# A change to a kernel

A Trainium2 kernel in Tile. Each change is traced through the code before it is run; then its result is given, and at the end why.

## The inputs

From the reference program:

~~~python
D_MODEL = 1024
BATCH = 1
SEQ = 256
DEPTH = 2
HEAD_DIM = 64
Q_BLOCK = 128
NSA_HEADS = 8
NSA_KV_HEADS = 2
CMP_LEN = 32
CMP_STRIDE = 16
CMP_HIDDEN = 256
SLC_LEN = 64
SLC_TOPN = 16
NSA_WINDOW = 512
FORCE_SCORE = 1e4
SB_HEADS = 4
SWA_HEADS = 4
SWA_KV_HEADS = 2
SWA_WINDOW = 128
NUM_BUCKETS = 32
MAX_DISTANCE = 128
N_BIAS_HEADS = NSA_HEADS + SWA_HEADS
D_FF = 2816
NORM_EPS = 1e-6
NEG_INF = -1e30
N_BRANCHES = 3
SPLIT_SIZES = (
    NSA_HEADS * HEAD_DIM,
    NSA_KV_HEADS * HEAD_DIM, NSA_KV_HEADS * HEAD_DIM,
    NSA_KV_HEADS * HEAD_DIM, NSA_KV_HEADS * HEAD_DIM,
    NSA_KV_HEADS * HEAD_DIM, NSA_KV_HEADS * HEAD_DIM,
    3 * NSA_HEADS,
    SB_HEADS * HEAD_DIM, SB_HEADS * HEAD_DIM, SB_HEADS * HEAD_DIM,
    SWA_HEADS * HEAD_DIM, SWA_KV_HEADS * HEAD_DIM, SWA_KV_HEADS * HEAD_DIM,
    N_BRANCHES * D_MODEL,
)
D_IN = sum(SPLIT_SIZES)
SPLIT_POINTS = tuple(int(p) for p in np.cumsum(SPLIT_SIZES)[:-1])
CHUNK = 64
N_MEM = 256
D_MIX = D_MODEL
def setup_inputs(seed=0):
    out = dict(first_inputs(seed))
    for name, value in second_inputs(seed + 1).items():
        if name != "x":
            out[name + "_2"] = value
    return out
def setup_inputs(seed=0):
    import zlib
    import numpy as np
    out = dict(_drawn_inputs(seed))
    spreads = {}
    factors = {'nsa_q_norm': 5.378,
     'nsa_k_norm': 4.363,
     'swa_q_norm': 8.0,
     'swa_k_norm': 3.403,
     'swa_sinks': 3.377,
     'gla_norm_g_2': 8.0,
     'b_s_2': 3.865,
     'sgu_ln_g_2': 5.336,
     'sgu_ln_b_2': 6.545,
     'b_router_2': 3.273}
    for name, (base, spread) in spreads.items():
        noise = np.random.default_rng([zlib.crc32(name.encode()), seed]).standard_normal(out[name].shape)
        drawn = base * np.exp(spread * noise) if base else spread * noise
        out[name] = __import__('jax').numpy.asarray(drawn.astype(out[name].dtype))
    for name, factor in factors.items():
        out[name] = (out[name] * factor).astype(out[name].dtype)
    return out
~~~

## The kernel

This version passes the check below. Parts that the changes do not touch are left out, as marked.

~~~python
import math
from contextlib import ExitStack, contextmanager
import numpy as np
import concourse.bass as bass
import concourse.tile as tile
from concourse import mybir
from concourse._compat import with_exitstack
FT = mybir.dt.float32
FR = mybir.dt.float32r
I32 = mybir.dt.int32
AF = mybir.ActivationFunctionType
OP = mybir.AluOpType
AX = mybir.AxisListType
PSUM = bass.MemoryType.PSUM
P = 128
S = 256
D = 1024
F = 2816
KD = D // P
# ... lines 20 to 25 left out
TB = ('tp', 'tp'), ('tp', 'mm'), ('tp', 'tp')
GW = 2,
# ... lines 28 to 30 left out
HU, HD, WB = 0, 2, 9
ROOMS = 13, 7
LS = 4, 1
# ... lines 34 to 41 left out
CUTS = [512, 256, 512, 512, 512, 512]
# ... lines 43 to 66 left out
):
# ... lines 68 to 70 left out
    active, queue, urgent = [], [], []
    def spawn(g, first=False):
        if next(g, active) is not active:
            active.append(g)
            if first:
                urgent.append(g)
        return g
    def tick(n=1, split=1):
        for _ in range(n):
            for g in list(active):
                if next(g, active) is active:
                    active.remove(g)
            if queue and not any(g in active for g in queue[0][0]):
                spawn(queue.pop(0)[1])
            pump(split, any(g in active for g in urgent))
    def finish(*gs):
        while any(g in active or any(g is q for _, q in queue) for g in gs):
            tick(split=0)
    def wait(n=0):
        for _ in range(n):
            yield
    consts = ctx.enter_context(tc.tile_pool(name="consts", bufs=1))
    act = ctx.enter_context(tc.tile_pool(name="act", bufs=2))
    ps = ctx.enter_context(tc.tile_pool(name="ps", bufs=2, space=PSUM))
# ... lines 95 to 113 left out
    def banks(**n):
        with tc.tile_pool(name="pt", bufs=1, space=PSUM, reuse_waits="tile") as pool:
            other_banks.update({tag: (pool, bufs) for tag, bufs in n.items()})
            yield
    def bank(tag):
        pool, bufs = other_banks.get(tag, (ps, 2))
# ... lines 120 to 124 left out
    def columns(c0, n, pool, *loads):
        rows = pool.tile([n, P], FT, name=f"rows{c0}") if pool else t2()[:n, :P]
        for r0, f0, t in loads:
            nc.sync.dma_start(rows[r0:r0 + t.shape[0], f0:f0 + t.shape[1]], t)
        def put():
            pt = bank("mm")[:, :n]
            nc.tensor.transpose(pt, rows, ident[:n, :n])
            nc.vector.tensor_copy(col[:, c0:c0 + n], pt)
# ... lines 133 to 142 left out
    def stream(raw_slots, unit_bufs, requests):
        with tc.tile_pool(name="w", bufs=1, reuse_waits="tile") as wp:
            units, asked = [], []
            for w, c0, n, *pool in requests:
# ... lines 147 to 149 left out
                asked.append((len(units), -(-kt // per) * len(ws), per, kt, n, len(ws)))
                for i, k0 in enumerate(range(0, kt, per)):
                    for m in ws:
                        units.append((m, c0, n, k0, min(per, kt - k0), bool(pool) and i % 4 in pool[0],
                                      isinstance(w, tuple)))
            now.update(room=unit_bufs, units=units, asked=asked, loads=[], parts=[], half=[], closed=0, open=0, busy=[])
# ... lines 156 to 160 left out
            assert not asked and now["closed"] == len(units)
    free, held, retired = [], [], []
    wanted = [0]
    def give(taken):
        for s in taken:
            if s not in retired:
                (held if s[2] and len(held) < wanted[0] else free).append(s)
    def hold(n):
        wanted[0] += n
        mine = [s for s in free if s[2]][:wanted[0] - len(held)]
        for s in mine:
            free.remove(s)
        held.extend(mine)
    def take(n, have=0):
        hold(n - have)
        while len(held) < n:
            before = len(now["parts"]), len(now["half"])
            pump()
            assert (len(now["parts"]), len(now["half"])) != before, "no room"
        wanted[0] -= n
        return [held.pop(0) for _ in range(n)]
# ... lines 182 to 190 left out
    def retire(mine):
        retired.extend(mine)
        free[:] = [s for s in free if s not in mine]
    def wanted_spare():
        ahead = now["units"][now["closed"]:max(len(now["loads"]), AHEAD)]
        return 2 * (min(now["room"], sum(not whole for *_, whole in ahead)) - now["open"])
    def used(*rooms):
        for s in rooms:
            if s[2] and s not in retired and len(now["spare"]) < wanted_spare():
                now["spare"].append(s)
            else:
                give([s])
    def load_ahead(upto=None):
        units, loads, spare = now["units"], now["loads"], now["spare"]
        while spare and len(spare) > wanted_spare():
# ... lines 206 to 214 stand in the diff
        units, parts, half = now["units"], now["parts"], now["half"]
        def second():
            if half:
                _, r, hi, lo, eng, at = half.pop()
                eng.tensor_sub(lo, r, hi.bitcast(FT))
                now["busy"].remove(at)
                used(at)
        load_ahead()
        while len(parts) < len(units) and (most > 0 if upto is None else len(parts) <= upto):
            *_, on_pool, whole = units[len(parts)]
            if len(parts) == len(now["loads"]):
                assert upto is None, "no room"
                break
            if whole:
                parts.append(None)
                continue
            if upto is None and any(whole for *_, whole in units[now["closed"]:len(parts)]):
                break
            if len(now["spare"]) < 2 + 2 * (upto is None):
                assert upto is None, "no room"
                break
            if hurry and not on_pool:
                return
            second()
            r, at = now["loads"][len(parts)]
            m, n = r.shape[1:]
            mine = [now["spare"].pop(0) for _ in range(2)]
            hi, lo = (block(at2, [UNIT], FR, t)[:, :m * n].rearrange("p (k n) -> p k n", n=n)
                      for at2, t in zip(mine, ("whi", "wlo")))
            nc.scalar.activation(hi, r, AF.Copy)
            half.append((len(parts), r, hi, lo, nc.gpsimd if on_pool else nc.vector, at))
            parts.append((hi, lo, mine))
            now["open"] += 1
            most -= 1
            load_ahead()
        if upto is None and most > 0 and not hurry or upto is not None and half and half[0][0] == upto:
            second()
    class Taken:
# ... lines 253 to 256 left out
        def unit(self, u):
            if u >= len(now["parts"]) or any(u == h[0] for h in now["half"]):
                pump(upto=u)
            return now["parts"][u] and now["parts"][u][:2]
        def __call__(self, k, j=None):
            hi, lo = (t[:, k % self.per] for t in self.unit(self.first + k // self.per))
            return (hi, lo) if j is None else (hi[:, j * 512:(j + 1) * 512], lo[:, j * 512:(j + 1) * 512])
        def whole(self, k, i=0):
            u = self.first + k // self.per * self.of + i
            self.unit(u)
            return now["loads"][u][0][:, k % self.per]
        def close(self, n=None):
            for _ in range(n or self.count):
                u = now["closed"]
                now["closed"] += 1
                if now["units"][u][-1]:
                    at = now["loads"][u][1]
# ... lines 274 to 283 left out
        def __init__(self, tiles, by_half=False):
# ... lines 285 to 296 left out
    def linear(xt, done, tag=None, halves=None):
# ... lines 298 to 301 left out
        for h, u in order:
            if halves and u == 0:
                finish(*halves[h])
# ... lines 305 to 310 left out
            tick()
    def out_product(yt, renew, upper, lower, hurry=False):
        o = [[bank(ACC[h]) for _ in range(2)] for h in range(NH)]
        gs = [[], []]
        for i, before in enumerate((upper, lower)):
            Ws = [Taken(), Taken()]
            for h in range(NH):
                finish(*before[h])
                for j, W in enumerate(Ws):
                    for u in range(W.count):
# ... lines 321 to 324 left out
                        if i and u == W.count - 1:
                            gs[h].append(spawn(renew(h, j, o[h][j]), hurry))
                        tick()
        return gs
# ... lines 329 to 332 left out
        tp = bank(tag).rearrange("p (k t) -> p k t", t=P)
# ... lines 334 to 336 left out
    def put4(dst, tp, scale=1.0, cols=None):
        xh, xl = dst
        if cols is None:
            nc.scalar.activation(xh, tp, AF.Copy, scale=scale)
            nc.vector.scalar_tensor_tensor(xl, tp, scale, xh.bitcast(FT), op0=OP.mult, op1=OP.subtract)
            return
        for k in range(4):
            nc.scalar.activation(xh[:, k], tp[:, k], AF.Copy, scale=cols[:, k:k + 1])
# ... lines 345 to 347 left out
    def renew_rms(h, j, c0, xt, rs, update=None):
        xs = x[h][j]
        if update:
            update(xs)
# ... lines 352 to 356 left out
        tp = transpose4(lambda k: xs[:, k * P:(k + 1) * P])
        yield
        put4(xt.four(h, 4 * j), tp, cols=col[:, c0 + 4 * j:c0 + 4 * j + 4])
        nc.scalar.activation(t2(), xs, AF.Square, accum_out=rs[h][:, j:j + 1])
# ... lines 361 to 366 left out
    def start_rms(c0):
        xt, rs = pair(), [None, None]
        return xt, rs, lambda h, j, update=None: renew_rms(h, j, c0, xt, rs, update)
    def first_norm(c0):
        xt, rs = pair(), [None, None]
        def turned(h, *tags):
            tps = [transpose4(lambda k: x[h][j][:, k * P:(k + 1) * P], tags[j]) for j in range(2)]
            yield
            c = [col[:, c0 + 4 * j:c0 + 4 * j + 4] for j in range(2)]
            hi, lo = zip(*(xt.four(h, 4 * j) for j in range(2)))
            for j in range(2):
                if h == j == 0:
                    for k in range(4):
                        nc.scalar.activation(hi[j][:, k], tps[j][:, k], AF.Copy, scale=c[j][:, k:k + 1])
                else:
                    nc.vector.tensor_mul(hi[j], tps[j], c[j][:, :, None].to_broadcast([P, 4, P]))
            yield from wait(FN[h])
            for j in range(2):
                for k in range(4):
                    nc.vector.scalar_tensor_tensor(lo[j][:, k], tps[j][:, k], c[j][:, k:k + 1], hi[j][:, k].bitcast(FT),
# ... lines 387 to 395 left out
        def second_half():
            yield from wait(FN[2])
            yield from turned(1, *ACC)
        g = turned(0, "tp", "tp")
        next(g)
        spawn(g)
        spawn(second_half())
        return xt, rs
    def gated(xt, ready, chunks, scale, factor, last=True, renew=None, between={}, up="tp"):
        ys = []
        def into(tag, halves, hooks, done):
            W = Taken()
            o = [bank(tag)[:, :W.n] for _ in range(NH)]
            if halves == "start":
                for i, parts in enumerate(((0, 0), (0, 1), (1, 0))):
                    for h in range(NH):
                        finish(*ready[h])
                        for u in range(W.count):
                            for k in W.ks(u):
                                nc.tensor.matmul(o[h], xt.at(h, k)[parts[0]], W(k)[parts[1]], start=i == k == 0,
                                                 stop=i == 2 and k == KD - 1)
                            if i == 2 and h:
                                W.close(1)
                            if i == 2 and u == W.count - 1:
                                done(h, o[h])
                            tick()
                return
            order = [(h, u) for h in range(NH) for u in range(W.count)] if halves else \
                [(h, u) for u in range(W.count) for h in range(NH)]
            for i, (h, u) in enumerate(order):
                for k in W.ks(u):
                    mm3(o[h], *xt.at(h, k), *W(k), k == 0, k == KD - 1)
                if h:
                    W.close(1)
                if u == W.count - 1:
                    done(h, o[h])
                tick()
                for at, f in hooks:
                    if at == i + 1:
                        f()
        def turned(h, u, n):
# ... lines 437 to 442 left out
            nc.scalar.activation(uh[:, :nf], tp[:, :nf], AF.Copy)
            nc.vector.tensor_sub(ul[:, :nf], tp[:, :nf], uh[:, :nf].bitcast(FT))
            return uh, ul
        def down(c, ut):
            W = Taken()
            if not ys:
                ys.extend([bank(ACC[h]) for _ in range(2)] for h in range(NH))
            for f in range(W.kt):
                for h in range(NH):
# ... lines 452 to 455 left out
                    tick()
        def last_down(c, ut, gs):
            W = Taken()
            if not ys:
                ys.extend([bank(ACC[h]) for _ in range(2)] for h in range(NH))
            for h in range(NH):
                for j in range(2):
                    for f in range(W.kt):
# ... lines 464 to 468 left out
                        if f == W.kt - 1 and renew:
                            gs[h].append(spawn(renew(h, j, ys[h][j])))
                        if f % 2:
                            tick()
        ut, u, gs, late = {}, [None, None], [[], []], [None] * 3
        for c in range(chunks):
            if c in between:
                between[c]()
# ... lines 477 to 486 left out
            into("mm", "start" if c == 0 else None, hooks, silu)
# ... lines 488 to 491 left out
            if c < chunks - 1:
                into(up, None, [], product)
            else:
                cnt = 8 * n // UNIT
                into(up, "up", [(cnt + max(1, cnt // 2), lambda: ut.update({0: turned(0, ss[0], n)}))], product)
                late[1:] = [ss[1], n]
            u = ss
        last_down(chunks - 1, ut, gs)
        return ys, gs
    def ffn(xt, rs, ready, start, between={}):
        nxt = start()
        r = lambda h: rs[h][:, 0:1]
        def renew(h, j, y):
            return nxt[-1](h, j, lambda xs: nc.vector.scalar_tensor_tensor(xs, y, 0.5, xs, op0=OP.mult, op1=OP.add))
        _, gs = gated(xt, ready, len(CUTS), r, r, renew=renew, between=between)
        return (*nxt[:-1], gs)
    def mixing_constants(fb, tmp):
# ... lines 509 to 522 left out
        turn = tmp.tile([P, P], FT, name="turn")
        turned = tmp.tile([P, 3, 4, S], FT, name="turned")
        puts = []
        def load():
            puts.extend(other_columns(tmp))
# ... lines 528 to 588 left out
    def mixing(l, cs, xt, rs, ready, start):
        nbias, tri, nones, dmul, dadd, rowm, sums, mine, nsink, pcp = cs
        nxt = start()
        with tc.tile_pool(name=f"mix{l}", bufs=1, reuse_waits="tile") as mp:
# ... lines 593 to 597 left out
            def headnorm(t, n, nr=1):
# ... lines 599 to 604 left out
                yield from wait(2)
# ... lines 606 to 609 left out
                yield from wait(2)
# ... lines 611 to 674 left out
            def post_D(p, h):
                t = natural(p, h, t2())
                yield from wait(3)
# ... lines 678 to 693 left out
            def blocks(c, into, *after):
# ... lines 695 to 704 left out
                yield from wait(2)
# ... lines 706 to 963 left out
            def products(post, tag=None, halves=None):
                gs = []
# ... lines 966 to 991 left out
            def merge(j):
                Ws = [Taken() for _ in range(3)]
                for h in range(NH):
                    m = merged[j, h] = mp.tile([P, 512], FT, name="m", tag="pr" if j == 0 else "m", bufs=3 - j)
                    for b, W in enumerate(Ws):
                        k0 = (0, 4, 6)[b]
# ... lines 998 to 1021 left out
            turns = []
# ... lines 1023 to 1028 left out
            gs = out_product(yt, renew, turns, turns)
# ... lines 1030 to 1041 left out
    def renew_plain(h, j, xt, update=None):
        xs = x[h][j]
# ... lines 1044 to 1047 left out
        tp = transpose4(lambda k: xs[:, k * P:(k + 1) * P])
# ... lines 1049 to 1054 left out
    def spread(pool, src, name, bufs=1):
# ... lines 1056 to 1060 left out
    def renew_norm(h, j, c0, rows, stats, xt, y, whole):
# ... lines 1062 to 1077 left out
        yield from wait(2)
        for i, (xs, y) in enumerate(zip(x[h], stats[h][1])):
# ... lines 1080 to 1095 left out
        yield from wait(TWS[c0 // 8 % 3])
# ... lines 1097 to 1100 left out
    def norm_rows(rows, l, i):
        while row_rooms or len(held) < 2:
            yield
        row_rooms.append(take(2, 2))
        for r, t in zip(row_rooms[0], (ln_g, ln_b)):
            rows.append(block(r, [D], name="rows"))
            nc.sync.dma_start(rows[-1], bass.AP(tensor=t.tensor, offset=t[l, i].offset, ap=[[0, P], [1, D]]))
    def start_norm(l, i, transposed=True, whole=False):
        rows = []
        hold(2)
        spawn(norm_rows(rows, l, i))
        xt = pair() if transposed else None
        stats = [None, None]
        def renew(h, j, y):
            return renew_norm(h, j, 8 * (3 * l + i), rows, stats, xt, y, whole)
        return xt, renew
    def new_memory(have=0):
        mine = take(4, have)
        return Parts([block(r, [4, S], FR, "mem") for r in mine]), mine
    def memory(memT, tag, have, *waits, apart=False):
        mine = take(2, have)
# ... lines 1122 to 1125 left out
        yield from wait(*waits)
# ... lines 1127 to 1135 left out
    def turned(moving, dst, j, tags, scale=1.0, late=False):
        W = Taken()
        ps4 = [None] * 4
        for u, f in [(u, 2 * i + f) for i in range(2) for u in range(W.count) for f in range(2)] if late else \
# ... lines 1140 to 1142 left out
                for k in W.ks(u):
# ... lines 1144 to 1147 left out
                    nc.tensor.matmul(ps4[f], wl, mh, start=False, stop=k == KD - 1)
                if f == 3:
                    W.close(1)
                if u == W.count - 1:
                    nc.scalar.activation(dst[j][:, f], ps4[f], AF.Copy, scale=scale)
                if f % 2:
                    tick()
    def memory_keys(memT, late=False):
        mine = take(2, 2)
        KT = [block(r, [4, S], name="KT") for r in mine]
        for j in range(2):
            turned(memT, KT, j, ("mm", "mm", "accA", "accA"), late=late and j == 0)
# ... lines 1160 to 1165 left out
    def moe_requests(l):
        into = lambda e: ((w_gate2[l, e], w_up2[l, e]), 0, 512)
        down = lambda e: ((w_down2[l, e],), 0, D)
        r = [into(0)]
        for e in range(15):
            r += [into(e + 1), down(e)]
        return [*r, down(15)]
    def second_constants(sp):
# ... lines 1174 to 1178 left out
        whole = sp.tile([P, 2], FT, name="whole")
        nc.gpsimd.memset(whole, 0.0)
        for c in range(2):
            nc.gpsimd.memset(whole[c * 64:(c + 1) * 64, c:c + 1], 1.0 / 16)
        one = t2()[:, :P]
        nc.gpsimd.memset(one, 1.0)
        before = sp.tile([P, P], FR, name="before")
        nc.gpsimd.affine_select(before, one, pattern=[[1, P]], compare_op=OP.is_gt, fill=0.0, base=0,
                                channel_multiplier=-1)
# ... lines 1188 to 1201 left out
        wr = sp.tile([P, KD, 16], FT, name="wr")
        nc.sync.dma_start(wr, w_router.rearrange("(k p) e -> p k e", p=P))
        wrs = sp.tile([P, KD, 32], FR, name="wrs")
        br = spread(sp, b_router, "br")
        def split():
            nc.scalar.activation(wrs[:, :, :16], wr, AF.Copy)
            nc.vector.tensor_sub(wrs[:, :, 16:], wr, wrs[:, :, :16].bitcast(FT))
        return split, (later, whole, before, ones, numbers, order, earlier, alpha, wrs, br, sp)
    def mix2(l, cs, xt, ready):
        later, whole, before, ones, numbers, order, earlier, alpha, wrs, br, sp = cs
        nxt, renew = start_norm(l, 0)
        if l:
            hold(4)
        with tc.tile_pool(name=f"mix2{l}", bufs=1, reuse_waits="tile") as mp:
            y_rooms, made = [], []
            def yt():
                if not made:
                    y_rooms.extend(take(4, 4))
                    made.append(Parts([block(r, [KD, P], FR, "y") for r in y_rooms], by_half=True))
# ... lines 1221 to 1227 left out
            sr = [mp.tile([P, 512], FT, name="sr", bufs=2) for _ in range(NH)]
            gl = mp.tile([P, NH, 256], FT, name="gl")
            qT = mp.tile([P, 2, S], FT, name="qT")
            kd = [mp.tile([P, 256], FT, name="kd", bufs=2) for _ in range(NH)]
            dec = mp.tile([P, 2, 4], FT, name="dec")
            v = [mp.tile([P, 512], FT, name="v", bufs=2) for _ in range(NH)]
            vg = [mp.tile([P, 512], FT, name="vg", bufs=2) for _ in range(NH)]
            an = mp.tile([P, NH, 17], FT, name="an")
            nc.gpsimd.memset(an, 1.0)
            def spatial():
                wsn = mp.tile([P, 4, P], FT, name="wsn", tag="ug", bufs=2)
                nc.sync.dma_start(wsn, w_s[l].rearrange("g t s -> t g s"))
                yield from wait(8)
# ... lines 1241 to 1244 left out
            def decay():
# ... lines 1246 to 1252 left out
                yield from wait(2)
                pa = bank("mm").rearrange("p (h n) -> p h n", h=NH)
# ... lines 1255 to 1265 left out
            def queries_keys(p, h, after):
                qn = mp.tile([P, 256], FT, name="qn", bufs=2)
                nc.scalar.activation(qn, p[:, :256], AF.Copy)
                nc.scalar.activation(kd[h], p[:, 256:], AF.Copy)
                yield from wait(2)
# ... lines 1271 to 1274 left out
                while after[0] in active:
                    yield
                yield
                pr = bank("mm")
                nc.tensor.matmul(pr[:, :256], later, gl[:, h], start=True, stop=True)
                for i in range(2):
                    nc.tensor.matmul(pr[:, 256 + 2 * i:258 + 2 * i], gl[:, h, i * P:(i + 1) * P], whole, start=True, stop=True)
# ... lines 1282 to 1288 left out
            def linear_attention(*after):
                while any(g in active for g in after):
                    yield
                st = None
                for h in range(NH):
                    po = bank("mm").rearrange("p (n d) -> p n d", d=P)
                    for c in range(2):
# ... lines 1296 to 1312 left out
                        yield from wait(2)
# ... lines 1314 to 1322 left out
                    yield from wait(2)
# ... lines 1324 to 1326 left out
                    yield from wait(2)
                    put4(yt().four(h, 0), transpose4(lambda k: on[:, k]), cols=col[:, GNC + 4 * l:GNC + 4 * l + 4])
                    yield
            def spatial_gate(p, h):
# ... lines 1331 to 1342 left out
                yield from wait(SW[0])
# ... lines 1344 to 1348 left out
                yield from wait(SW[1])
                pm = bank("mm").rearrange("p (g c) -> p g c", c=P)
                for g in range(4):
                    nc.tensor.matmul(pm[:, g], wst[:, g], v3[:, g], start=True, stop=True)
                while h not in ug:
# ... lines 1354 to 1360 left out
                yield from wait(2)
                put4(yt().four(h, 4), transpose4(lambda k: o[:, k]))
                yield
            spawn(spatial())
# ... lines 1365 to 1370 left out
            def values(p, h):
                nc.scalar.activation(v[h], p, AF.Copy)
# ... lines 1373 to 1376 left out
            dg = spawn(decay())
            qk, sg = [], []
            linear(xt, lambda p, h: qk.append(spawn(queries_keys(p, h, [dg]))))
            linear(xt, values)
            la = spawn(linear_attention(dg, *qk))
            linear(xt, rest_of_r)
            linear(xt, lambda p, h: sg.append(spawn(spatial_gate(p, h))))
            linear(xt, gelu_u)
            finish(la)
            gs = out_product(yt(), renew, [[], []], [[sg[0]], [sg[1]]])
            hold(4)
            give(y_rooms)
            return nxt, gs
    def memory_attention(l, cs, xt, ready, memT, KT):
        (memT, mem_rooms), (KT, KT_rooms) = memT, KT
        nxt, renew = start_norm(l, 1)
        with tc.tile_pool(name=f"xa{l}", bufs=1, reuse_waits="tile") as mp:
            V_rooms, qT_rooms = take(2, 2), take(2, 2)
            V = [block(r, [D], name="V") for r in V_rooms]
            qT = [block(r, [4, S], name="qT") for r in qT_rooms]
            def head_pair(h, i, ot):
                s = bank("mm").rearrange("p (a m) -> p a m", a=2)
# ... lines 1399 to 1413 left out
                yield from wait(2)
# ... lines 1415 to 1419 left out
                nc.scalar.activation(eT, tp, AF.Copy)
                yield from wait(2)
                o = bank("mm").rearrange("p (a q) -> p a q", q=P)
# ... lines 1423 to 1430 left out
            for j in range(2):
                linear(memT, lambda p, h: nc.scalar.activation(V[h][:, j * 512:(j + 1) * 512], p, AF.Copy))
            hold(4)
            give(mem_rooms)
            finish(*ready[0], *ready[1])
            o_rooms = take(4, 4)
            ot = Parts([block(r, [KD, P], FR, "o") for r in o_rooms], by_half=True)
            gs = {}
            for j in range(2):
                turned(xt, qT, j, ("accA", "accA", "accB", "accB"), 1.0 / 16)
                for h in range(NH):
# ... lines 1442 to 1452 stand in the diff
                return mp.tile([P, *shape], dt, name=name)
            gate = small("gate", NH, 4, 4)
# ... lines 1455 to 1468 stand in the diff
                p = bank("tp")[:32, :S]
                for i in range(2):
                    for k in range(KD):
                        nc.tensor.matmul(p, wrs[:, k], xt.both(k)[i], start=i == 0 and k == 0, stop=i == 1 and k == KD - 1)
                lt = t2()[:32, :S]
                nc.vector.tensor_copy(lt, p)
                pump(LS[0])
                tp = tbank()[:, :2, :32]
                for h in range(NH):
                    nc.tensor.transpose(tp[:, h], lt[:, h * P:(h + 1) * P], ident[:32, :32])
                residual()
# ... lines 1480 to 1496 left out
                gs = small("gs", NH, 4)
                gm = small("gm", NH)
                sel = small("sel", NH, 4)
                nc.vector.tensor_reduce(gs.rearrange("p h g -> p (h g)"), best, axis=AX.X, op=OP.max)
                nc.vector.tensor_reduce(gm, gs, axis=AX.X, op=OP.max)
                yield
                b3 = lambda t, n: t[:, :, None].to_broadcast([P, NH, n])
                nc.vector.tensor_tensor(gs, gs, b3(gm, 4), op=OP.is_equal)
                nc.vector.tensor_mul(gs, gs, order[:, None, :].to_broadcast([P, NH, 4]))
                nc.vector.tensor_reduce(gm, gs, axis=AX.X, op=OP.max)
                nc.vector.tensor_tensor(sel, gs, b3(gm, 4), op=OP.is_equal)
# ... lines 1508 to 1534 left out
                nc.vector.tensor_mul(gate, b4(sel, False), b4(ing, True))
                nc.vector.scalar_tensor_tensor(place, pp[:, :2], 1.0, took.bitcast(FT), op0=OP.add, op1=OP.mult)
                nc.vector.tensor_scalar(place, place, -1.0, None, op0=OP.add)
                cnt = small("cnt", 1)
                nc.vector.tensor_reduce(cnt, pp[:, 2], axis=AX.X, op=OP.max)
                nc.vector.tensor_copy(cnti, cnt)
                yield
            gates = gate.rearrange("p h g e -> p h (g e)")
            picks, xgs, back = {}, {}, {}
            def gather(q):
                pick = picks[q] = mp.tile([P, NH, 4, CAP], FR, name="pick", bufs=2)
                for h in range(NH):
# ... lines 1547 to 1557 stand in the diff
                            for part in range(2):
                                nc.tensor.matmul(p[:, k].rearrange("p e s -> p (e s)"),
                                                 xn[part][h][:, (2 * i + k) * P:(2 * i + k + 1) * P],
                                                 pick[:, h].rearrange("p e s -> p (e s)"), start=h == part == 0,
                                                 stop=h == part == 1)
                    o = xgs[q][i // 2][:, i % 2 * 2:i % 2 * 2 + 2]
                    if i % 2:
# ... lines 1565 to 1579 stand in the diff
                bk = mp.tile([P, NH, P], FR, name="back", bufs=2)
                gw = mp.tile([P, 1], FT, name="gw", bufs=2)
# ... lines 1582 to 1588 stand in the diff
                    for j in range(2):
                        nc.tensor.matmul(ys[h][j], alpha, x[h][j], start=True, stop=False)
                give(x_rooms)
                x_rooms.clear()
            def warm(n):
                p = bank("mm")
                for _ in range(n):
                    nc.tensor.matmul(p, ones, ones[:, None, :].to_broadcast([P, 4, P]), start=True, stop=True)
            spawn(natural())
            rt = spawn(router())
            while rt in active:
                tick(split=0)
            def one_by_one(w, c0, n):
                at = {}
                hi, lo = (mp.tile([P, 512], FR, name="pick", bufs=2) for _ in range(2))
                r = [mp.tile([P, 256], FT, name="pk", bufs=2) for _ in range(2)]
                def W(k, j=0):
                    if (k, j) not in at:
                        for i, t in enumerate(r):
                            c = slice(i * 256, (i + 1) * 256)
                            c1 = c0 + j * 512 + i * 256
                            nc.sync.dma_start(t, w[k * P:(k + 1) * P, c1:c1 + 256])
                            nc.scalar.activation(hi[:, c], t, AF.Copy)
                            nc.vector.tensor_sub(lo[:, c], t, hi[:, c].bitcast(FT))
                        at.clear()
                        at[k, j] = hi, lo
                    return at[k, j]
                return W
            def slow_expert(e, rest):
                p = {}
                for i, w in enumerate((w_gate2, w_up2)):
                    W = one_by_one(w[l, e], 0, 512)
                    for h in range(NH):
                        p[i, h] = bank("tp" if i and h else "mm")
                    for k in range(KD):
                        for h in range(NH):
                            mm3(p[i, h], *xt.at(h, k), *W(k), k == 0, k == KD - 1)
                W = one_by_one(w_down2[l, e], 0, D)
                ut = []
                for h in range(NH):
# ... lines 1629 to 1631 left out
                    tp = bank("mm").rearrange("p (k t) -> p k t", t=P)
                    for f in range(4):
                        nc.tensor.transpose(tp[:, f], u[:, f * P:(f + 1) * P], ident)
                    uh, ul = (t2(FR).rearrange("p (f t) -> p f t", t=P) for _ in range(2))
                    nc.scalar.activation(uh, tp, AF.Copy)
                    nc.vector.tensor_sub(ul, tp, uh.bitcast(FT))
                    ut.append((uh, ul))
# ... lines 1639 to 1644 left out
            def into(e, hooks={}):
                W = Taken()
                p = bank("mm")
                for u in range(W.count // 2):
                    for k in W.ks(u):
                        for i in range(2):
                            nc.tensor.matmul(p[half(i)], xgs[e // 4][k // 4][:, k % 4, e % 4], W.whole(k, i),
                                             start=k == 0, stop=k == KD - 1)
                    W.close(2)
                    if u == W.count // 2 - 1:
                        c[e] = t2()
                        nc.scalar.activation(c[e], p, AF.Copy)
                    if u in hooks:
                        hooks[u]()
                    tick(2)
            def turn(e):
                tp = tbank()
                for f in range(4):
                    nc.tensor.transpose(tp[:, f], c[e][:, f * P:(f + 1) * P], ident)
                s, uu[e] = (t2()[:, :4 * CAP].rearrange("p (f s) -> p f s", s=CAP) for _ in range(2))
                nc.scalar.activation(s, tp[:, :, half(0)], AF.Silu)
                nc.vector.tensor_mul(uu[e], tp[:, :, half(1)], s)
            def down(e, hook=None):
                W = Taken()
                p = bank("mm")
                for f in range(4):
                    for j in range(2):
                        nc.tensor.matmul(p[half(j)], uu[e][:, f], W.whole(f)[:, j * 512:(j + 1) * 512],
                                         start=f == 0, stop=f == 3)
                    W.close(1)
                    if f == 3:
                        gw = back[e][1]
                        yh, yl = yy[e] = t2(FR), t2(FR)
                        nc.scalar.activation(yh, p, AF.Copy, scale=gw)
                        nc.vector.scalar_tensor_tensor(yl, p, gw, yh.bitcast(FT), op0=OP.mult, op1=OP.subtract)
                    if f == HD and hook:
                        hook()
                    tick()
            def scatter(e, then=None):
                for h in range(NH):
                    for i in range(2):
                        for j in range(2):
                            nc.tensor.matmul(ys[h][j], back[e][0][half(j), h], yy[e][i][half(j)], start=False,
                                             stop=e == 15 and i == 1)
                    for j in range(2):
                        if then:
                            then(h, j)
# ... lines 1692 to 1698 stand in the diff
                nc.vector.scalar_tensor_tensor(rest, place, CAP - 0.5, gates, op0=OP.is_gt, op1=OP.mult)
# ... lines 1700 to 1717 stand in the diff
                    memT = new_memory(4)
                    mt = spawn(memory(memT[0], "tp", 2, ME[2], apart=True))
                if e == XE:
                    hold(2)
                if e == 13:
                    less_room()
                if e == SN:
                    nxt, renew = start_norm(l, 2, transposed=l == 0, whole=True)
                if e == 15:
                    x_rooms.extend(take(2, 2))
                    place_x()
# ... lines 1729 to 1739 stand in the diff
            ready = [[], []]
            scatter(15, lambda h, j: ready[h].append(spawn(renew(h, j, ys[h][j]))))
            if l:
                return
            turns.close()
            turns.enter_context(banks(mm=2, tp=2))
            KT = memory_keys(memT[0], True)
        return nxt, ready, memT, KT
    requests = []
    for l in range(2):
        requests += gated_requests(ffn1_w_gate[l], ffn1_w_up[l], ffn1_w_down[l], CUTS) + mixing_requests(l) + \
# ... lines 1751 to 1753 left out
    with tc.manual_schedule(engines=managed), stream(*ST, requests), ExitStack() as es, ExitStack() as turns:
        turns.enter_context(banks(mm=2, tp=2))
        with tc.tile_pool(name="fb", bufs=1) as fb:
# ... lines 1757 to 1765 left out
            for l in range(2):
                if l == 0:
                    with tc.tile_pool(name="tmp", bufs=1) as tmp:
# ... lines 1769 to 1775 left out
        sp = es.enter_context(tc.tile_pool(name="sb", bufs=1))
        split, cs = second_constants(sp)
        with rooms(sp, ROOMS[0], lasting=True):
            hold(12)
            memT = new_memory(4)
            parts = memory(memT[0], "mm", 2)
            step = lambda: next(parts, None)
            xt, _, ready = ffn(xt, rs, ready, start_plain, {1: step, 2: step, 3: step, 4: step,
                                                            5: lambda: (step(), step(), split())})
            KT = memory_keys(memT[0])
            for l in range(2):
                xt, ready = mix2(l, cs, xt, ready)
                with tc.tile_pool(name=f"rooms{l}", bufs=1, reuse_waits="tile") as more, rooms(more, ROOMS[1]) as less_room:
                    xt, ready = memory_attention(l, cs, xt, ready, memT, KT)
                    r = moe(l, cs, xt, ready, turns, less_room)
                if l == 0:
                    xt, ready, memT, KT = r
            finish(*active)
# ... lines 1794 to 1800 left out
def kernel(**inputs):
# ... lines 1802 to 1811 left out
    for name, a in given.items():
        arrays[f"in_{name}_dram"] = a
        args.append(nc.dram_tensor(f"in_{name}_dram", a.shape, _mybir.dt.from_np(a.dtype), kind="ExternalInput").ap())
    for i, (shape, dtype) in enumerate(_OUTS):
        dt = _mybir.dt.from_np(_np.dtype(dtype))
        args.append(nc.dram_tensor(f"out_{i}_dram", shape, dt, kind="ExternalOutput").ap())
# ... lines 1818 to 1821 left out
~~~

## The check

Each version is built for the chip and then run in the instruction-level simulator with its race detector on. The run must end, and the outputs must be finite and agree with the reference within bounds. A version can fail by a data race, a semaphore race, a deadlock, NaN or inf, wrong values, a read of memory that it has not written, or a refusal by the build. The simulator fills memory that was never written with NaN and refuses most reads of bytes that still belong to an earlier tile. Tile gives a tile its slot at its first write; tiles of one tag take their slots in the order in which the code first writes them, while other ready work may be reordered; a deadlock over slots is found when the kernel is built.

## Change 1, to the kernel above

~~~diff
--- before.py
+++ after.py
@@ -206,9 +206,12 @@
             give([spare.pop()])
         while len(loads) < min(len(units), upto or len(units)) and free:
             at = free.pop(0)
-            w, c0, n, k0, m, _, _ = units[len(loads)]
+            w, c0, n, k0, m, _, whole = units[len(loads)]
             r = block(at, [UNIT], name="raw")[:, :m * n].rearrange("p (k n) -> p k n", n=n)
-            nc.sync.dma_start(r, w[k0 * P:(k0 + m) * P, c0:c0 + n].rearrange("(k p) n -> p k n", p=P))
+            if whole and m > 1:
+                nc.sync.dma_start(r, w[:, c0:c0 + n].rearrange("(p k) n -> p k n", p=P)[:, k0:k0 + m])
+            else:
+                nc.sync.dma_start(r, w[k0 * P:(k0 + m) * P, c0:c0 + n].rearrange("(k p) n -> p k n", p=P))
             loads.append((r, at))
             now["busy"].append(at)
     def pump(most=1, hurry=False, upto=None):
@@ -1442,11 +1445,11 @@
                     gs[j, h] = head_pair(h, j, ot)
                     queue.append(((), gs[j, h]))
             gs = out_product(ot, renew, *([[gs[j, h]] for h in range(NH)] for j in range(2)), hurry=True)
-            hold(4)
+            hold(6)
             give(V_rooms + qT_rooms + KT_rooms + o_rooms)
             return nxt, gs
     def moe(l, cs, xt, ready, turns, less_room):
-        xg_rooms, xn_rooms = [], take(4, 4)
+        xg_rooms, xn_rooms = take(2, 2), take(4, 4)
         later, whole, before, ones, numbers, order, earlier, alpha, wrs, br, sp = cs
         with tc.tile_pool(name=f"moe{l}", bufs=1, reuse_waits="tile") as mp:
             def small(name, *shape, dt=FT):
@@ -1455,14 +1458,16 @@
             place = small("place", NH, 16)
             cnti = mp.tile([P, 1], I32, name="cnti")
             xn = [[block(r, [D], FR, "xn") for r in xn_rooms[i::2]] for i in range(2)]
+            eighths = lambda t, j: t.rearrange("p (k m) -> p k m", k=KD)[:, :, j * 64:j * 64 + 64]
             def natural():
                 for h in range(NH):
                     while any(g in active for g in ready[h]):
                         yield
                     for j in range(2):
-                        hi, lo = (t[h][:, j * 512:(j + 1) * 512] for t in xn)
-                        nc.scalar.activation(hi, x[h][j], AF.Copy)
-                        nc.gpsimd.tensor_sub(lo, x[h][j], hi.bitcast(FT))
+                        hi, lo = (eighths(t[h], j) for t in xn)
+                        xs = x[h][j].rearrange("p (m k) -> p k m", k=KD)
+                        nc.scalar.activation(hi, xs, AF.Copy)
+                        nc.gpsimd.tensor_sub(lo, xs, hi.bitcast(FT))
             def router():
                 while any(g in active for g in ready[0] + ready[1]):
                     yield
@@ -1547,11 +1552,10 @@
                     nc.vector.tensor_tensor(pick[:, h], numbers[:, None, :].to_broadcast([P, 4, CAP]),
                                             place[:, h, 4 * q:4 * q + 4][:, :, None].to_broadcast([P, 4, CAP]),
                                             op=OP.is_equal)
-                if q % 2:
-                    xg_rooms.extend(take(2, 2))
                 xgs[q] = [block(r, [4, 4, CAP], name="xg") for r in (xg_rooms if q % 2 else pair_rooms[:2])]
-                yield from wait(GW[0] if q else 0)
                 for i in range(4):
+                    if i or q:
+                        yield
                     p = bank("tp" if q else "mm").rearrange("p (k e s) -> p k e s", k=2, s=CAP)
                     for k in range(2):
                         for h in range(NH):
@@ -1565,15 +1569,16 @@
                         nc.vector.tensor_copy(o, p)
                     else:
                         nc.scalar.activation(o, p, AF.Copy)
-                    yield from wait(2 if q else 0)
                 if q == 3:
                     give(xn_rooms)
-            def way_back(e):
+                yield
+            def gated_places(e):
                 pk = mp.tile([P, NH, 2, CAP], FT, name="pk", bufs=2)
                 for h in range(NH):
                     nc.gpsimd.tensor_scalar(pk[:, h], picks[e // 4][:, h, e % 4][:, None, :].bitcast(FT).to_broadcast([P, 2, CAP]),
                                             gates[:, h, e:e + 1], None, op0=OP.mult)
-                yield from wait(WB)
+                return pk
+            def way_back(e, pk):
                 tp = tbank()[:, :2]
                 for h in range(NH):
                     nc.tensor.transpose(tp[:, h], pk[:, h].rearrange("p a s -> p (a s)"), ident)
@@ -1582,7 +1587,6 @@
                 nc.vector.tensor_scalar(bk, tp, 0.0, None, op0=OP.is_gt)
                 nc.vector.tensor_reduce(gw, tp, axis=AX.XY, op=OP.add)
                 back[e] = bk, gw
-                yield
             ys = [[bank(ACC[h]) for _ in range(2)] for h in range(NH)]
             def residual():
                 for h in range(NH):
@@ -1692,7 +1696,7 @@
                     tick()
             c, uu, yy = {}, {}, {}
             turns.close()
-            turns.enter_context(banks(mm=3, tp=1))
+            turns.enter_context(banks(mm=2, tp=2))
             most = nc.values_load(cnti[0:1, 0:1], min_val=0, max_val=S)
             with tc.If(most > CAP):
                 rest = mp.tile([P, NH, 16], FT, name="rest")
@@ -1700,18 +1704,18 @@
                 for e in range(16):
                     slow_expert(e, rest)
             nc.scalar.activation(t2()[:, :1], gates[:, 0, 0:1], AF.Silu)
-            gs = [spawn(gather(0)), spawn(way_back(0))]
-            while gs[0] in active:
-                tick(split=LS[1])
-            into(0)
+            for _ in gather(0):
+                pump(LS[1])
+            pk = gated_places(0)
+            rest_of = gather(1)
+            next(rest_of)
+            into(0, {1: lambda: (way_back(0, pk), next(rest_of))})
             for e in range(16):
-                if e in (0, 6):
-                    hold(2)
-                if e in (7, 15):
+                if e == 15:
                     give(xg_rooms)
-                    xg_rooms.clear()
-                if e in (1, 4, 8):
-                    gs.append(spawn(gather(len(gs) - 1)))
+                if e in (3, 7):
+                    rest_of = gather(e // 4 + 2)
+                    next(rest_of)
                 if e == ME[0] and l == 0:
                     hold(8)
                 if e == ME[1] and l == 0:
@@ -1729,11 +1733,14 @@
                     down(15)
                     scatter(14)
                     break
-                if e % 4 == 3:
-                    finish(gs[-1])
-                wt = spawn(way_back(e + 1))
-                into(e + 1, {0: lambda: turn(e), 2: lambda: e and scatter(e - 1)})
-                finish(wt)
+                pk = gated_places(e + 1)
+                def between():
+                    turn(e)
+                    way_back(e + 1, pk)
+                    if e:
+                        scatter(e - 1)
+                    next(rest_of, None)
+                into(e + 1, {1: between})
                 down(e, (lambda: turn(15)) if e == 14 else None)
             if l == 0:
                 finish(mt)
~~~

### Trace

1. The hunks, in order.
- `load_ahead`: whole units with `m > 1` load DRAM rows `(p k)` instead of `(k p)`. It touches the raw rooms.
- `memory_attention`: `hold(4)` becomes `hold(6)`. `moe` then takes two xg rooms and four xn rooms at once.
- `natural`: xn is written through `eighths`, a permuted column order.
- `gather`: no room taking, and new yield points.
- `way_back`: split into `gated_places` (tag pk) and a plain function (tags back, gw, one `tbank`).
- PSUM: `banks(mm=3, tp=1)` becomes `banks(mm=2, tp=2)`.
- Expert loop: gathers are stepped by hand. `between` runs turn, way_back, scatter and one gather step at u=1.

2. Do weight rows and token columns still match? The new load puts row 8p+k at partition p, chunk k, for a 1024-row gate or up matrix. In `natural`, `xs = x[h][j].rearrange("p (m k) -> p k m", k=KD)` reads column 512j+8m+k. It writes xn position 128k+64j+m.
   - With p=64j+m, the source column is 512j+8m+k = 8p+k, the weight's row.
   - First: j=0, m=0, k=0 is column 0 with row 0. Middle: j=1, m=3, k=5 is column 541, p=67, and 8·67+5=541. Last: j=1, m=63, k=7 is 1023, p=127.
   - `gather` reads xn columns `(2 * i + k) * P` onward as chunk 2i+k, and `into` pairs chunk k with `W.whole(k, i)`. The products are the same sums.

3. Do down weights keep the old order? `down` closes one unit for each f and reads all 1024 columns by `W.whole(f)[:, j * 512:(j + 1) * 512]`, so a unit there is one chunk, m=1, and the else branch loads it. Gate and up have n=512, two chunks per unit, so m=2. Their slice `[:, k0:k0 + m]` covers k0 = 0, 2, 4, 6 of 8. `slow_expert` loads its own weights from DRAM and uses `xt`, so it is unaffected.

4. Are the permuted operands legal? Output `hi` is [128, 8, 64] with steps 128 and 1; input has steps 1 and 8. Partitions stay in dim 0, and everything is 4-byte SBUF data, so GpSimd touches no PSUM. j=0 and j=1 cover positions 0..63 and 64..127 of each chunk, so all 1024 columns are written. `natural` is spawned before `router`, waits for the same `ready`, and has no later yield. It is therefore traced before the router loop ends, and so before `gather(0)`.

5. Room balance. `hold(6)` matches `take(2, 2)` plus `take(4, 4)`, and ten rooms are given back right after it. The removed `hold(2)` at e=0 and e=6 match the removed takes inside `gather`. `give(xg_rooms)` now runs once, at e=15, after `into(15)` was issued at e=14.
   - xn is given back later: the old gather 3 finished during e=8, the new one at e=10. If `ME[0]` falls there, four fewer rooms circulate for about two experts. `ME` and `ST` are left out, so the total cannot be formed. Each expert closes twelve units, and these refill `held`.

6. Gather schedule. For q=0 no yield comes before i=0, and the `for` loop drains it.
   - q=1: `next` makes the pick and stops before i=0; the hook of `into(0)` does i=0; e=0, 1, 2 do i=1, 2, 3. Expert 4 starts at e=3.
   - q=2: starts at e=3, and `between` at e=3..6 does i=0..3; expert 8 starts at e=7.
   - q=3: starts at e=7 and ends at e=10; expert 12 starts at e=11.
   
   The sets of q=1, 2 and 3 are each complete one expert before use. At e=14 `next(rest_of, None)` tolerates exhaustion.

7. Overwritten picks and rooms. pick has two slots. picks[2] replaces picks[0] at e=3; the last reader of picks[0], `gated_places(3)`, was at e=2. picks[3] replaces picks[1] at e=7, after `gated_places(7)` at e=6. xgs[2] reuses `pair_rooms[:2]` after `into(3)` at e=2. xgs[3] reuses xg rooms after `into(7)` at e=6. All readers come earlier in the code.

8. PSUM. Four accumulator banks plus 2+2 is eight. At e: `into` holds one mm tile while turn, way_back and the gather step use tp in turn. `down` takes the other mm, whose previous content was already copied out. Each tp tile is written and its readers issued inside one call, so two slots rotate.

9. The back tag, `bufs=2`. `between` calls `way_back(e + 1, pk)`, which writes back[e+1], before `scatter(e - 1)` reads back[e-1]. Those share a slot. Formerly `WB` = 9 ticks put the write after the scatter: at u=2 the scatter ran around ticks 5 and 6, and the write came at tick 9. Is there a cycle now?
   - The VectorE `tensor_scalar(bk, ...)` must wait for the release of back[e-1], that is, for the TensorE matmuls of `scatter(e - 1)`.
   - TensorE before them holds turn's transposes (need c[e] from ScalarE) and way_back's transposes (need pk from GpSimd and a tp slot). None needs bk[e+1].
   - The matmuls need yy[e-1] and back[e-1], written by earlier instructions.
   
   VectorE waits for TensorE, TensorE waits for nothing behind that VectorE write, so the wait resolves. The slot goes at the first write, after release, so no data is lost. gw[e-1] was last read in `down(e-1)`.

10. What can come between h=0 and h=1 of that scatter? One `tick()`, which advances `memory` by one step at l=0. A step whose TensorE work waited for VectorE work of the same step would close a cycle through the blocked bk write. Its tp tile takes turn's slot, whose readers precede bk. The body of `memory` is left out; `put4` evacuates after transposing, and `apart=True` is passed. The printed lines show no such step. At l=1 no `memory` is spawned.

11. Names. `way_back` has no yield left, so its call executes. `pk`, `rest_of` and `e` are read by closures run within the same iteration. The old `gs` list has no remaining printed use in the loop. `pk` has two slots: pk[e+1] replaces pk[e-1], whose transposes preceded.

12. Forecast: the riskiest access is the write of back[e+1] ahead of the scatter of back[e-1]. It closes because the freeing matmuls are on TensorE and depend on nothing behind the blocked VectorE write. Next come the later release of xn rooms and the unseen `memory` step; neither is shown to fail. The row permutation agrees on both operands. A pass is expected, with a build deadlock over slots as the main alternative.

Verdict before the run: it passes the check (chance of passing: 70 in 100).

### Result

The version deadlocked.

~~~text
DeadlockException: Deadlock detected!
Tile pk_13434 (needed by I-13460, InstDMACopy from kernel.py::1614) is waiting for a slot of tag 'pk' (without tag= or offset=, a tile's tag is its name) of pool 'moe0' (bufs=2); all of that tag's slots are held by pk_13332, pk_13333.
Tile mm_13334 (needed by I-13342, InstMatmult from kernel.py::283) is waiting for a slot of tag 'mm' (without tag= or offset=, a tile's tag is its name) of pool 'pt' (bufs=2); all of that tag's slots are held by mm_13232, mm_13233.
If the tiles on a line above must be live at the same time, raise bufs= for their tag or give some of them another tag.
  line 1825, in kernel: with _tile.TileContext(nc) as tc:
~~~

## Trying a fix

The trace's step 8 counts only the expert loop; the fault is in `slow_expert`. There `p[i, h] = bank("tp" if i and h else "mm")` asks for three mm tiles and one tp tile: p[0, 0], p[0, 1] and p[1, 0] are mm. All four stay live until gate and up are combined after both passes. `banks(mm=2, tp=2)`, set by the change in place of `banks(mm=3, tp=1)`, has two mm slots. The message's mm_13232 and mm_13233 are the gate sums; mm_13334, wanted by a matmul, is p[1, 0]. pk_13332 and pk_13333 are the up pass's raw tiles; pk_13434, for the down weights' DMA, waits behind that stuck pass. A repair must fit four live tiles into two of each tag. Taking both up sums from tp does so and keeps the new split.

~~~diff
--- before.py
+++ after.py
@@ -1624,5 +1624,5 @@
                     W = one_by_one(w[l, e], 0, 512)
                     for h in range(NH):
-                        p[i, h] = bank("tp" if i and h else "mm")
+                        p[i, h] = bank("tp" if i else "mm")
                     for k in range(KD):
                         for h in range(NH):
~~~

Gate then holds two mm slots and up two tp slots, so no fifth tile is needed before the combination. The transposes into mm follow the reads of p for the same h, which likely free a gate slot. The down products in left-out lines likely add into `ys`; if they need three mm tiles, the build stops again. The hidden risk is the early write of back[e+1] together with an unseen `memory` step. A pass is more likely than not. Chance of passing: 76 in 100.

The patched version passed the check.

The run confirms that two mm and two tp slots hold the slow path's gate and up sums, and that no deadlock remains in the build; the patched version was not run on a chip. The printed result does not show whether the inputs enter `with tc.If(most > CAP):`, so the pass bears out the build of the slow path and not the values that it computes. The forecast guessed at left-out lines for the combination and the down products. Fitting four live tiles into two of each tag is one repair, not the only one: copying the gate sums out of PSUM before the up pass would also lower the count. The patch cures the fault and keeps the whole change; it gives up only the tp slot that the old assignment left free under the new split.

## Why change 1 failed

A tag's simultaneously live tiles must not exceed its slots; the message states this rule. It holds inside `with tc.If(most > CAP):` as well, because that body is built whether or not the inputs take it. Before the change `banks(mm=3, tp=1)` protected these lines: its slots matched the assignment of the gate and up sums exactly, tag by tag. An unchanged total of four did not.

On a chip. The build stops while the instructions are being ordered, so no program exists and nothing reaches a chip.

The trace in hindsight. Step 8 went wrong. It summed "Four accumulator banks plus 2+2 is eight" and then followed the tags only through the loop of `into`, `down`, turn and gather. It left out the other code built under the new banks, although the lines right after `turns.enter_context(banks(mm=2, tp=2))` build `slow_expert` sixteen times.

Step 3 named `slow_expert` but cleared it on weight order and on its use of `xt`, without its banks.

The cycle that steps 9 and 10 tested, over the back tag, is not what the message reports, and the patched version passes with that order unchanged. Step 12 therefore ranked the wrong access as the riskiest, and its expected pass was false, though it named a build deadlock over slots as the alternative.

To carry over. When a change moves slots between tags, PSUM banks or others, count the simultaneously live tiles of each tag on every path built while that pool is open, including the body of a `tc.If` that the inputs may never take; an unchanged total shows that the banks still fit in PSUM, not that each tag has enough slots.
